# A change to a kernel

A Trainium2 kernel in Tile for eight cores. Each change is traced through the code before it is run; then its result is given, and at the end why.

## The inputs

From the reference program:

~~~python
D_MODEL = 1024
BATCH = 1
SEQ = 512
DEPTH = 2
HEAD_DIM = 64
N_HEADS = D_MODEL // HEAD_DIM
MOBA_HEADS = N_HEADS // 4
DIL_HEADS = N_HEADS - MOBA_HEADS
SB_HEAD_DIM = 128
SB_HEADS = D_MODEL // SB_HEAD_DIM
MOBA_BLOCK = 256
MOBA_TOPK = 3
DILATED_PAIRS = ((128, 1), (512, 4), (2048, 16))
Q_BLOCK = 128
SB_GROUP_BLOCKS = 8
SB_CUM = 64
FFN_DIM = ((8 * D_MODEL // 3 + 127) // 128) * 128
CONV_WIDTH = 3
ROPE_THETA = 10000.0
LN_EPS = 1e-5
N_EVEN = (DEPTH + 1) // 2
N_ODD = DEPTH // 2
DEEPNORM_ALPHA = (2 * DEPTH) ** 0.25
DEEPNORM_BETA = (8 * DEPTH) ** -0.25
kernel_name = "hybrid_moba_dilated_stickbreak_convffn"
_drawn_inputs = setup_float32
def setup_float32(seed: int = 0) -> dict:
    key = jax.random.key(0)
    ks = jax.random.split(key, 20)
    D, F = D_MODEL, FFN_DIM
    sd = D ** -0.5
    def qkv_weight(k0, n):
        a, b, c = jax.random.split(k0, 3)
        wq = jax.random.normal(a, (n, D, D), jnp.float32) * sd
        wk = jax.random.normal(b, (n, D, D), jnp.float32) * sd
        wv = jax.random.normal(c, (n, D, D), jnp.float32) * sd * DEEPNORM_BETA
        return jnp.concatenate([wq, wk, wv], axis=-1)
    return {
        "x": jax.random.normal(ks[0], (BATCH, SEQ, D), jnp.float32),
        "w_qkv_ab": qkv_weight(ks[1], N_EVEN),
        "w_o_ab": jax.random.normal(ks[2], (N_EVEN, D, D), jnp.float32) * sd * DEEPNORM_BETA,
        "w_qkv_c": qkv_weight(ks[3], N_ODD),
        "w_o_c": jax.random.normal(ks[4], (N_ODD, D, D), jnp.float32) * sd * DEEPNORM_BETA,
        "ln_mix_g": 1.0 + 0.02 * jax.random.normal(ks[5], (DEPTH, D), jnp.float32),
        "ln_mix_b": 0.02 * jax.random.normal(ks[6], (DEPTH, D), jnp.float32),
        "w_up": jax.random.normal(ks[7], (DEPTH, D, 2 * F), jnp.float32) * sd * DEEPNORM_BETA,
        "conv_w": jax.random.normal(ks[8], (DEPTH, CONV_WIDTH, 2 * F), jnp.float32) * CONV_WIDTH ** -0.5,
        "conv_b": 0.01 * jax.random.normal(ks[9], (DEPTH, 2 * F), jnp.float32),
        "w_down": jax.random.normal(ks[10], (DEPTH, F, D), jnp.float32) * F ** -0.5 * DEEPNORM_BETA,
        "ln_ffn_g": 1.0 + 0.02 * jax.random.normal(ks[11], (DEPTH, D), jnp.float32),
        "ln_ffn_b": 0.02 * jax.random.normal(ks[12], (DEPTH, D), jnp.float32),
    }
def setup_float32(seed=0):
    import zlib
    import numpy as np
    out = dict(_drawn_inputs(seed))
    spreads = {}
    factors = {'conv_b': 29.443}
    for name, (base, spread) in spreads.items():
        noise = np.random.default_rng([zlib.crc32(name.encode()), seed]).standard_normal(out[name].shape)
        drawn = base * np.exp(spread * noise) if base else spread * noise
        out[name] = __import__('jax').numpy.asarray(drawn.astype(out[name].dtype))
    for name, factor in factors.items():
        out[name] = (out[name] * factor).astype(out[name].dtype)
    return out
def setup_inputs():
    return {k: jnp.asarray(v).astype(jnp.bfloat16) for k, v in setup_float32(0).items()}
~~~

## The kernel

This version passes the check below. Parts that the changes do not touch are left out, as marked.

~~~python
import numpy as np
import ml_dtypes
from concourse import mybir, bass
import concourse.tile as tile
BF = mybir.dt.bfloat16
F32 = mybir.dt.float32
ACT = mybir.ActivationFunctionType
ALU = mybir.AluOpType
AX = mybir.AxisListType
G8 = [list(range(8))]
S, D, F = 512, 1024, 2816
FS = F // 8
ALPHA = float((2 * 2) ** 0.25)
EPS = 1e-5
NEG = -1.0e30
def input_shard_spec():
    return {}
def _tables():
    bf = ml_dtypes.bfloat16
    ident = np.eye(128, dtype=np.float32)
    rot = np.zeros((128, 128), np.float32)
    for h in range(2):
# ... lines 23 to 42 left out
    c = np.tile(np.cos(ang), (4, 1)).astype(np.float32)
    s = np.tile(np.sin(ang), (4, 1)).astype(np.float32)
    rope = np.stack([c, s], 1)
    return cst, masks, rope
def kernel(tc, ins, outs):
# ... lines 48 to 55 left out
    NOSYNC = mybir.DependencyInfo(mybir.DependencyClass.NoSync, mybir.DependencyReason.DATA)
    SYNC = mybir.DependencyInfo(mybir.DependencyClass.Sync, mybir.DependencyReason.DATA)
    with contextlib.ExitStack() as es:
        cp = es.enter_context(tc.sbuf_pool(name="const", bufs=1))
        wp = es.enter_context(tc.sbuf_pool(name="weights", bufs=1))
        ap = es.enter_context(tc.sbuf_pool(name="acts", bufs=1))
        w2p = es.enter_context(tc.sbuf_pool(name="work", bufs=2))
        w3p = es.enter_context(tc.sbuf_pool(name="work3", bufs=3))
        psu = [es.enter_context(tc.psum_pool(name=f"psu{h}", bufs=3)) for h in range(2)]
        pso = [es.enter_context(tc.psum_pool(name=f"pso{h}", bufs=1)) for h in range(2)]
        def psum_u(name, h, shape=(128, 512), dt=F32):
            return psu[h].tile(list(shape), dt, name=name, tag=f"u{h}")
        cst = cp.tile([128, 6, 128], BF, name="cst")
        xall = ap.tile([128, 2, 8 * 512], BF, name="xall", tag="xall")
        xn = xall[:, 0, :].rearrange("p (t d) -> p t d", t=4)
        xo = ap.tile([64, D], BF, name="xo")
        mask = cp.tile([128, 2, 512], BF, name="mask")
        rope = cp.tile([128, 2, 512], F32, name="rope")
# ... lines 74 to 76 left out
        pid = nc.sync.partition_id()
        wqkv, wo, wup, wdn = [None] * 2, [None] * 2, [None] * 2, [None] * 2
        def dma(after=None, **kw):
            d = nc.sync.dma_start(**kw)
            if after is not None:
                tc.add_manual_dep(d.ins, after.ins.name, SYNC, reason="load gate")
            return d
        def load_wqkv(l, after=None):
            src = ins["w_qkv_ab"] if l == 0 else ins["w_qkv_c"]
            w = wp.tile([128, 8, 3, 128], BF, name=f"wqkv{l}")
            for j in range(3):
                dma(after, out=w[:, :, j, :],
                    in_=src[0, :, bass.ds(pid * 128 + j * D, 128)].rearrange("(c p) n -> p c n", p=128))
            wqkv[l] = w
        def load_wo(l, after=None):
            src = ins["w_o_ab"] if l == 0 else ins["w_o_c"]
            w = wp.tile([128, 8, D], BF, name=f"wo{l}", tag=f"wo{l}")
            for h in range(4):
                dma(after, out=w[:, 2 * h:2 * h + 2, :],
                    in_=src[0, 256 * h:256 * h + 256, :].rearrange("(c p) n -> p c n", p=128))
            wo[l] = w
        def load_wup(l, j, after=None):
            if j == 0:
                wup[l] = wp.tile([128, 8, 2, FS], BF, name=f"wup{l}")
            dma(after, out=wup[l][:, :, j, :],
                in_=ins["w_up"][l, :, bass.ds(pid * FS + j * F, FS)].rearrange("(c p) n -> p c n", p=128))
        def load_wdn(l, after=None):
            w = wp.tile([128, 3, D], BF, name=f"wdn{l}")
            dma(after, out=w[:, 0:2, :], in_=ins["w_down"][l, bass.ds(pid * FS, 256), :].rearrange("(j p) d -> p j d", p=128))
            dma(after, out=w[0:96, 2, :], in_=ins["w_down"][l, bass.ds(pid * FS + 256, 96), :])
            wdn[l] = w
        pid_s = nc.gpsimd.partition_id()
        gbrow = cp.tile([2, D], BF, name="gbrow")
        nc.gpsimd.dma_start(out=gbrow[0:1, :], in_=ins["ln_ffn_g"][1:2, :])
        nc.gpsimd.dma_start(out=gbrow[1:2, :], in_=ins["ln_ffn_b"][1:2, :])
        prow = cp.tile([8, D], BF, name="prow")
        for i, n in enumerate(["ln_mix_g", "ln_mix_b", "ln_ffn_g", "ln_ffn_b"]):
            nc.gpsimd.dma_start(out=prow[2 * i:2 * i + 2, :], in_=ins[n][:, :])
        crow = cp.tile([16, FS], BF, name="crow")
        for j in range(2):
            nc.gpsimd.dma_start(out=crow[6 * j:6 * j + 6, :],
                in_=ins["conv_w"][:, :, bass.ds(pid_s * FS + j * F, FS)].rearrange("l j f -> (l j) f"))
            nc.gpsimd.dma_start(out=crow[12 + 2 * j:14 + 2 * j, :], in_=ins["conv_b"][:, bass.ds(pid_s * FS + j * F, FS)])
        load_wqkv(0)
        dma(out=rope[:], in_=rope_d[:, :, :])
        dma(out=mask[:], in_=mask_d[bass.ds(pid, 1), :, :, :].rearrange("o p a b -> (o p) a b"))
        for h in range(2):
            dma(out=xo[32 * h:32 * h + 32, :], in_=x_in[0, bass.ds(pid * 32 + 256 * h, 32), :])
        load_wo(0)
        load_wup(0, 0)
        load_wup(0, 1)
        dma(out=cst[:, 2:6, :], in_=cst_d[:, 2:6, :])
        ident = cst[:, 0, :]
        rot = cst[:, 1, :]
        tri = cst[:, 2, :]
        mones = cst[:, 3, :]
        strict = cst[:, 4, :]
        mean_w = cst[:, 5, :]
        one_t = cp.tile([128, 1], F32, name="one_t")
        lna_t = cp.tile([128, 1], F32, name="lna_t")
        nc.vector.memset(lna_t[:], float(np.log(ALPHA)))
        nc.vector.memset(one_t[:], 1.0)
        warm = cp.tile([128, 512], BF, name="warm")
        nc.vector.memset(warm[:], 0.0)
        vpad = ap.tile([128, 4, 4, 64], BF, name="vpad")
        nc.gpsimd.memset(vpad[:], 0.0)
        qpad = ap.tile([128, 2, 512], BF, name="qpad")
        nc.gpsimd.memset(qpad[:], 0.0)
        def warmup(n, name):
            ps = psum_u(f"warm_{name}", 0)
            for _ in range(n):
                nc.tensor.matmul(ps[:], lhsT=warm[:, 0:128], rhs=warm[:], start=True, stop=True)
        tab = {"pre": None, "name": None, "used": []}
        def table(name):
            if tab["name"] == name:
                return
            pre = nc.scalar.preload_act_table_set(name)
            for u in tab["used"]:
                tc.add_manual_dep(pre.ins, u.name, NOSYNC, reason="act table")
            tab.update(pre=pre, name=name, used=[])
        def act(o, i, func, **kw):
            table("silu_and_others" if func == ACT.Silu else "natural_log_exp_and_others")
            a_ = nc.scalar.activation(o, i, func, **kw)
            tc.add_manual_dep(a_.ins, tab["pre"].ins.name, NOSYNC, reason="act table")
            tab["used"].append(a_.ins)
            return a_
# ... lines 163 to 165 left out
        for c in range(8):
            pt = psum_u(f"xt{c}", c % 2, dt=BF)
            for t in range(4):
                nc.tensor.transpose(pt[:, t * 128:(t + 1) * 128], xn[:, t, c * 128:(c + 1) * 128], ident)
            if c % 2 == 0:
                nc.vector.tensor_copy(xT[:, c, :], pt[:])
            else:
                nc.scalar.copy(xT[:, c, :], pt[:])
        par = cp.tile([128, 8, 8], F32, name="par")
        cpm = cp.tile([128, 3, 16], F32, name="cpm")
        parb = cp.tile([128, 8, 8], BF, name="parb")
        gb = cp.tile([128, 8, 8, 32], BF, name="gb")
        ab = {i: cp.tile([128, 8, 32], F32, name=f"ab{i}") for i in (2, 3, 6)}
        ub = [ap.tile([128, 2, 514], BF, name=f"ub{c}") for c in range(3)]
        for c in range(3):
            nc.gpsimd.memset(ub[c][:, :, 0:2], 0.0)
        res0 = [ap.tile([128, 8, 32], F32, name=f"res0{h}") for h in range(2)]
        def setup_params():
            pt = psum_u("xo_t", 0, dt=BF)
            for c in range(8):
                nc.tensor.transpose(pt[:, c * 64:(c + 1) * 64], xo[:, c * 128:(c + 1) * 128], cst[0:64, 0, 0:64])
# ... lines 187 to 199 left out
            for i in range(8):
                nc.gpsimd.tensor_copy(gb[:, i, :, :], par[:, :, i:i + 1].broadcast_to([128, 8, 32]))
        def alpha_rows(i):
            nc.gpsimd.tensor_scalar(ab[i][:], par[:, :, i:i + 1].broadcast_to([128, 8, 32]), ALPHA, None, op0=ALU.mult)
        dgt = {}
        def conv_diags(l):
            c, n = 2, 96
            for j in range(2):
                for i in range(3):
                    d = cp.tile([128, 128], BF, name=f"dt{l}{j}{i}")
                    nc.vector.tensor_scalar(d[0:n, 0:n], ident[0:n, 0:n], cpm[0:n, c, 6 * j + 3 * l + i:6 * j + 3 * l + i + 1],
                                            None, op0=ALU.mult)
                    dgt[l, c, j, i] = d
        wrows = {}
        def weight_rows(name, w, gi, tiles):
            width = tiles[-1][1] + tiles[-1][2]
            t = cp.tile([2, width], BF, name=f"wr_{name}")
# ... lines 217 to 223 left out
            cols = w2p.tile([128, 16], BF, name=f"wcs_{name}", tag="wcs")
# ... lines 225 to 238 left out
        UPT = [((j, slice(c * 128, min(c * 128 + 128, FS))), j * FS + c * 128, 128 if c < 2 else 96)
               for j in range(2) for c in range(3)]
        QKT = [((j,), j * 128, 128) for j in range(3)]
        def exchange(dst, src, st, **pat):
            with tc.collective(replica_groups=G8, shared_outs=[dst], sems=1, stream=st) as cc:
                (r,) = cc.sems
                inc = cc.remote_dma_broadcast_einops(dst, src, remote_sem=r, **pat)
                cc.wait_inc(r, inc, acquire=[dst])
                return cc.last_trigger
        def a2a(dst, src, st):
            return exchange(dst, src, st, rearrange="R p S f -> S p R f")
        def allgather(dst, src, st):
            return exchange(dst, src, st, repeat="R p f -> S p R f")
        STR = ["sa", "sb"]
        STT = ["ta", "tb"]
        def stats(tag, yb, m_ps):
            sq = w2p.tile([128, 256], BF, name=f"sq_{tag}", tag="ln_sq")
# ... lines 256 to 261 left out
            nm = w2p.tile([128, 32], F32, name=f"nm_{tag}", tag="ln_nm")
            v = w2p.tile([128, 32], F32, name=f"v_{tag}", tag="ln_v")
            nc.vector.tensor_scalar(nm[:], st[:, 0:32], -1.0, None, op0=ALU.mult)
            nc.scalar.activation(v[:], st[:, 0:32], ACT.Square)
            nc.vector.tensor_tensor(v[:], st[:, 32:64], v[:], op=ALU.subtract)
            nc.vector.tensor_scalar(v[:], v[:], 0.0, EPS, op0=ALU.max, op1=ALU.add)
            act(v[:], v[:], ACT.Ln)
            return nm, v
        def norm_send(tag, h, m_ps, rx, gi, bi, last=False):
            yb = w2p.tile([128, 256], BF, name=f"yb_{tag}", tag="ln_yb")
            yg = w2p.tile([128, 256], BF, name=f"yg_{tag}", tag="ln_yg")
            xg = w2p.tile([128, 8, 8, 32], BF, name=f"xg_{tag}", tag="xg")
            rxf = rx[:].rearrange("p a b -> p (a b)")
            with tc.high_priority(offset=300):
                nc.vector.tensor_tensor(yb[:], rxf, m_ps[:, 0:256], op=ALU.add)
                yg_op = nc.vector.tensor_tensor(yg[:], yb[:], gb[:, gi, :, :].rearrange("p a b -> p (a b)"), op=ALU.mult)
            trig = allgather(xg[:].rearrange("p r c t -> p r (c t)"), yg[:], STR[h])
            yf = None
            if not last:
                yf = w2p.tile([128, 8, 32], F32, name=f"yf_{tag}", tag="ln_yf")
                with tc.issue_after(yg_op.ins):
                    nc.vector.tensor_tensor(yf[:].rearrange("p a b -> p (a b)"), rxf, m_ps[:, 0:256], op=ALU.add)
            return dict(tag=tag, h=h, m_ps=m_ps, gi=gi, bi=bi, yb=yb, yf=yf, xg=xg, trig=trig)
        def norm_stats(n):
            tag, h = n["tag"], n["h"]
            sg = w2p.tile([128, 8, 48], F32, name=f"sg_{tag}", tag="lsg")
            msg = w2p.tile([128, 48], F32, name=f"msg_{tag}", tag="msg")
            with tc.high_priority(offset=300):
                nm, v = stats(tag, n["yb"], n["m_ps"])
                act(msg[:, 0:32], v[:], ACT.Exp, scale=-0.5)
                act(msg[:, 32:48].bitcast(BF), v[:], ACT.Exp, scale=0.5)
                nc.vector.tensor_copy(msg[0:1, 32:48].bitcast(BF), nm[0:1, :])
            n["trig"] = allgather(sg[:], msg[:], STT[h])
            if n["yf"] is not None:
                ars = w2p.tile([128, 32], F32, name=f"ars_{tag}", tag="ln_ars")
                act(ars[:], v[:], ACT.Exp, scale=-0.5, bias=lna_t[:])
                n.update(nm=nm, ars=ars)
            return n["xg"], sg
        def residual(n, after):
            tag, h, yf = n["tag"], n["h"], n["yf"]
            rn = w2p.tile([128, 8, 32], F32, name=f"rn_{tag}", tag=f"ln_rn{h}")
            bc = [128, 8, 32]
            with tc.issue_after(after.ins):
                nc.gpsimd.tensor_tensor(yf[:], yf[:], n["nm"][:].unsqueeze(1).broadcast_to(bc), op=ALU.add)
                nc.gpsimd.tensor_tensor(yf[:], yf[:], n["ars"][:].unsqueeze(1).broadcast_to(bc), op=ALU.mult)
                nc.gpsimd.tensor_tensor(yf[:], yf[:], gb[:, n["gi"], :, :], op=ALU.mult)
                nc.gpsimd.tensor_tensor(rn[:], yf[:], ab[n["bi"]][:], op=ALU.add)
            return rn
        def rstd_of(sg, n=128):
            return sg[0:n, :, 0:32]
        def out_proj(l, h, o_ps, res):
            oT = w2p.tile([128, 256], BF, name=f"oT{l}{h}", tag="oT")
            nc.vector.tensor_copy(oT[:, 0:128], o_ps[:, 0:128])
            nc.scalar.copy(oT[:, 128:256], o_ps[:, 128:256])
            oA = w2p.tile([128, 8, 32], BF, name=f"oA{l}{h}", tag="oA")
            trig = a2a(oA[:], oT[:].rearrange("p (s f) -> p s f", s=8), STR[h])
            return oA, trig
        def out_mm(l, h, oA):
            m_ps = pso[h].tile([128, 512], F32, name=f"m{l}{h}", tag="o")
            for c in range(8):
                for r in range(8):
                    nc.tensor.matmul(m_ps[:, c * 32:(c + 1) * 32], lhsT=wo[l][:, r, c * 128:(c + 1) * 128], rhs=oA[:, r, :],
                                     start=(r == 0), stop=(r == 7))
            return m_ps
        def keep_warm(ps, n):
            for _ in range(n):
                nc.tensor.matmul(ps[:, 0:128], lhsT=warm[:, 0:128], rhs=warm[:, 0:128], start=True, stop=True,
                                 skip_group_check=True)
        ups = {}
        def up_mm(l, h, c, xs, js=(0, 1)):
            n = 128 if c < 2 else 96
            if 0 in js:
                if c == 0:
                    ups[l, h, "hT"] = w2p.tile([128, 3, 256], BF, name=f"hT{l}{h}", tag="hT")
                if (l, h, c) not in ups:
                    ups[l, h, c] = psum_u(f"up{l}{h}_{c}", h)
            ps = ups[l, h, c]
            for j in js:
                for k in range(8):
                    nc.tensor.matmul(ps[0:n, j * 256:(j + 1) * 256], lhsT=wup[l][:, k, j, c * 128:c * 128 + n],
                                     rhs=xs["xg"][:, :, k, :], start=(j == 0 and k == 0), stop=False, skip_group_check=True)
        def conv_taps(l, c, j):
            n = 128 if c < 2 else 96
            i = 6 * j + 3 * l
            return [cpm[0:n, c, i + t:i + t + 1] for t in range(3)], cpm[0:n, c, 12 + 2 * j + l:13 + 2 * j + l]
        def up_norm(l, h, c, sg):
            n = 128 if c < 2 else 96
            ps = ups[l, h, c]
            u = ub[c]
            for j in range(2):
                nc.tensor.matmul(ps[0:n, j * 256:(j + 1) * 256],
                                 lhsT=wrows[f"up{l}"][:, j * FS + c * 128:j * FS + c * 128 + n],
                                 rhs=sg[0:2, :, 32:48].bitcast(BF), start=False, stop=True, skip_group_check=True)
            nc.vector.tensor_tensor(u[0:n, :, 2 + 256 * h:258 + 256 * h].rearrange("p j (r t) -> p j r t", r=8),
                                    ps[0:n, :].rearrange("p (j r t) -> p j r t", j=2, r=8),
                                    rstd_of(sg, n).unsqueeze(1).broadcast_to([n, 2, 8, 32]), op=ALU.mult)
        def conv_vec(l, h, c):
            n = 128 if c < 2 else 96
            cvs = []
            for j in range(2):
                (w0, w1, w2), b = conv_taps(l, c, j)
                us = [ub[c][0:n, j, 256 * h + i:256 * h + i + 256] for i in range(3)]
                t = w3p.tile([128, 256], F32, name=f"ct{l}{h}{c}{j}", tag="ct")
                nc.scalar.activation(t[0:n, :], us[2], ACT.Identity, scale=w2, bias=b)
                nc.vector.scalar_tensor_tensor(t[0:n, :], us[1], w1, t[0:n, :], op0=ALU.mult, op1=ALU.add)
                if j == 0:
                    nc.vector.scalar_tensor_tensor(t[0:n, :], us[0], w0, t[0:n, :], op0=ALU.mult, op1=ALU.add)
                else:
                    o = w3p.tile([128, 256], BF, name=f"cv{l}{h}{c}", tag="cc")
                    nc.vector.scalar_tensor_tensor(o[0:n, :], us[0], w0, t[0:n, :], op0=ALU.mult, op1=ALU.add)
                    t = o
                cvs.append(t)
            ups[l, h, c, "cv"] = cvs
        def conv_silu(l, h, c):
            n = 128 if c < 2 else 96
            cvs = ups[l, h, c, "cv"]
            g = w3p.tile([128, 256], BF, name=f"sg{l}{h}_{c}", tag="sg")
            act(g[0:n, :], cvs[0][0:n, :], ACT.Silu)
            nc.vector.tensor_tensor(ups[l, h, "hT"][0:n, c, :], cvs[1][0:n, :], g[0:n, :], op=ALU.mult)
        def conv_pe(l, h, c):
            n = 128 if c < 2 else 96
            ps = ups[l, h, c]
            cvs = []
            for j in range(2):
                o = ps[0:n, j * 256:(j + 1) * 256]
                for i in range(3):
                    nc.tensor.matmul(o, lhsT=dgt[l, c, j, i][0:n, 0:n], rhs=ub[c][0:n, j, 256 * h + i:256 * h + i + 256],
                                     start=(i == 0), stop=(i == 2))
                cvs.append(o)
            g = w3p.tile([128, 256], BF, name=f"sg{l}{h}_{c}", tag="sg")
            act(g[0:n, :], cvs[0], ACT.Silu, bias=conv_taps(l, c, 0)[1])
            nc.vector.scalar_tensor_tensor(ups[l, h, "hT"][0:n, c, :], cvs[1], conv_taps(l, c, 1)[1], g[0:n, :],
                                           op0=ALU.add, op1=ALU.mult)
        def ffn_down(l, h):
            hT = ups[l, h, "hT"]
            sb = w2p.tile([128, 8, 8, 32], BF, name=f"sb{l}{h}", tag="sb")
            rb = w2p.tile([128, 8, 8, 32], BF, name=f"rb{l}{h}", tag="rb")
            for c2 in range(4):
                if c2 == 2:
                    yield None
                ps = psum_u(f"dn{l}{h}_{c2}", h)
                for ci in range(2):
                    c = 2 * c2 + ci
                    for j in range(3):
                        n = 128 if j < 2 else 96
                        nc.tensor.matmul(ps[:, ci * 256:(ci + 1) * 256], lhsT=wdn[l][0:n, j, c * 128:(c + 1) * 128],
                                         rhs=hT[0:n, j, :], start=(j == 0), stop=(j == 2))
                with tc.high_priority(offset=300):
                    src = ps[:].rearrange("p (c s t) -> p s c t", c=2, s=8)
                    if c2 % 2 == 0:
                        nc.scalar.copy(sb[:, :, 2 * c2:2 * c2 + 2, :], src)
                    else:
                        nc.vector.tensor_copy(sb[:, :, 2 * c2:2 * c2 + 2, :], src)
            trig = a2a(rb[:].rearrange("p r c t -> p r (c t)"), sb[:].rearrange("p s c t -> p s (c t)"), STR[h])
            yield rb, trig
        def ffn_reduce(l, h, rb):
            m_ps = pso[h].tile([128, 512], F32, name=f"f{l}{h}", tag="o")
            for r in range(8):
                nc.tensor.matmul(m_ps[:, 0:256], lhsT=ident, rhs=rb[:, r, :, :].rearrange("p c t -> p (c t)"),
                                 start=(r == 0), stop=(r == 7))
            return m_ps
        def proj0(j):
            ps = psum_u(f"qk{j}", j)
            for k in range(8):
                nc.tensor.matmul(ps[:], lhsT=wqkv[0][:, k, j, :], rhs=xT[:, k, :], start=(k == 0), stop=(k == 7))
            c1 = w2p.tile([128, 512], BF, name=f"rc{j}", tag="spt")
            s1 = w2p.tile([128, 512], BF, name=f"rs{j}", tag="a")
            nc.vector.tensor_tensor(c1[:], ps[:], rope[:, 0, :], op=ALU.mult)
            nc.vector.tensor_tensor(s1[:], ps[:], rope[:, 1, :], op=ALU.mult)
            return c1, s1
        def rope_mm(j, cs):
            p2 = psum_u(f"rp{j}", j)
            nc.tensor.matmul(p2[:], lhsT=ident, rhs=cs[0][:], start=True, stop=False)
            nc.tensor.matmul(p2[:], lhsT=rot, rhs=cs[1][:], start=False, stop=True)
            return p2
        kT = ap.tile([128, 512], BF, name="kT")
# ... lines 438 to 450 left out
        nmx = cp.tile([128, 8], F32, name="nmx")
        sm = cp.tile([128, 8], F32, name="sm")
        rs = cp.tile([128, 8], F32, name="rsm")
        def attn0(hf):
            o_ps = pso[hf].tile([128, 512], F32, name=f"oT0_{hf}", tag="o")
            qts = (0, 1) if hf == 0 else (2, 3)
            Ps, dgs = {}, {}
            for h in range(2):
                for qt in qts:
                    W = (qt + 1) * 128
# ... lines 461 to 468 left out
                    P = ap.tile([128, 512], BF, name=f"P{h}{qt}", tag=f"P{h}{qt}")
                    act(P[:, 0:W], s_ps[:, 0:W], ACT.Exp, bias=nmx[:, i:i + 1], accum_out=sm[:, i:i + 1])
                    nc.vector.reciprocal(rs[:, i:i + 1], sm[:, i:i + 1])
                    dg = ap.tile([128, 128], BF, name=f"dg{h}{qt}")
# ... lines 473 to 475 left out
        def attn0_pv(hf, st_):
# ... lines 477 to 479 left out
            def pv():
                h, kb, o0, PT = late.pop(0)
                nc.tensor.matmul(o_ps[:, o0:256], lhsT=vpad[:, kb, 2 * h:2 * h + 2, :].rearrange("p a b -> p (a b)"),
                                 rhs=PT[:, o0:256], start=(h == 0 and kb == 0), stop=(h == 1 and kb == nk - 1),
                                 skip_group_check=True)
            for h in range(2):
                for kb in range(nk):
# ... lines 487 to 492 left out
                    PT = w3p.tile([128, 256], BF, name=f"PT{hf}{h}{kb}", tag="cc")
# ... lines 494 to 512 left out
        m_a = out_mm(0, 0, oAa)
        na = norm_send("m00", 0, m_a, res0[0], 0, 2)
        rows0 = weight_rows("up0", wup[0], 0, UPT)
        next(rows0)
        xa = norm_stats(na)
        m_b = out_mm(0, 1, oAb)
        nb = norm_send("m01", 1, m_b, res0[1], 0, 2)
        conv_diags(0)
        def ffn(l, na, xa, mid1, mid2):
            mid1()
            nb, xb = mid2()
            conv_silu(l, 0, 0)
            up_norm(l, 0, 1, xa[1])
            conv_vec(l, 0, 1)
            conv_silu(l, 0, 1)
            up_mm(l, 0, 2, na)
            up_norm(l, 0, 2, xa[1])
            up_mm(l, 1, 0, nb)
            conv_pe(l, 0, 2)
            up_norm(l, 1, 0, xb[1])
            conv_vec(l, 1, 0)
            conv_silu(l, 1, 0)
            up_mm(l, 1, 1, nb)
            up_norm(l, 1, 1, xb[1])
            conv_vec(l, 1, 1)
            conv_silu(l, 1, 1)
            dn = ffn_down(l, 0)
            next(dn)
            pa, ta = next(dn)
            up_mm(l, 1, 2, nb)
            up_norm(l, 1, 2, xb[1])
            return pa, ta
        box = {}
        def mid1_0():
            up_mm(0, 0, 0, na, (0,))
            next(rows0)
            box["xb"] = norm_stats(nb)
            up_mm(0, 0, 0, na, (1,))
            next(rows0)
            box["ra"] = residual(na, nb["trig"])
            box["rb"] = residual(nb, nb["trig"])
            load_wdn(0, after=nb["trig"])
            load_wqkv(1, after=nb["trig"])
            load_wo(1, after=nb["trig"])
            load_wup(1, 0, after=nb["trig"])
            up_norm(0, 0, 0, xa[1])
            conv_vec(0, 0, 0)
            up_mm(0, 0, 1, na)
        pa, trig_pa = ffn(0, na, xa, mid1_0, lambda: (nb, box["xb"]))
        load_wup(1, 1, after=trig_pa)
# ... lines 563 to 565 left out
        m_a = ffn_reduce(0, 0, pa)
        alpha_rows(6)
        na = norm_send("f00", 0, m_a, box["ra"], 4, 6)
        dn = ffn_down(0, 1)
        next(dn)
        xa = norm_stats(na)
        pb, trig_pb = next(dn)
        next(rowsq)
        qT1 = ap.tile([128, 512], BF, name="qT1", tag="P00")
        kT1 = ap.tile([128, 512], BF, name="kT1", tag="P10")
        v1 = ap.tile([128, 4, 128], BF, name="v1", tag="P01")
        vT1 = ap.tile([128, 512], BF, name="vT1", tag="P11")
        def qkv1_mm(h, xg, j, ps=None):
            if ps is None:
                ps = psum_u(f"qkv1_{h}{j}", h)
            for k in range(8):
                nc.tensor.matmul(ps[:, 0:256], lhsT=wqkv[1][:, k, j, :], rhs=xg[:, :, k, :], start=(k == 0), stop=False)
            return ps
        def qkv1_norm(h, ps3, sg):
            cs = slice(256 * h, 256 * h + 256)
            for j in (2, 0, 1):
                ps = ps3[j]
                nc.tensor.matmul(ps[:, 0:256], lhsT=wrows["qkv"][:, j * 128:(j + 1) * 128], rhs=sg[0:2, :, 32:48].bitcast(BF),
                                 start=False, stop=True)
                dst = (qT1, kT1, vT1)[j][:, cs].rearrange("p (r t) -> p r t", r=8)
                src = ps[:, 0:256].rearrange("p (r t) -> p r t", r=8)
                if j == 0:
                    nc.vector.scalar_tensor_tensor(dst, src, float(128 ** -0.5), rstd_of(sg), op0=ALU.mult, op1=ALU.mult)
                else:
                    nc.vector.tensor_tensor(dst, src, rstd_of(sg), op=ALU.mult)
        def v1_transpose(h):
            pv1 = psum_u(f"v1p{h}", h, dt=BF)
            for t in range(2):
                nc.tensor.transpose(pv1[:, t * 128:(t + 1) * 128], vT1[:, (2 * h + t) * 128:(2 * h + t + 1) * 128], ident)
            nc.vector.tensor_copy(v1[:, 2 * h:2 * h + 2, :].rearrange("p a b -> p (a b)"), pv1[:, 0:256])
        def attn1_z(hf):
            Q0 = 256 * hf
            groups = [[1, 0]] if hf == 0 else [[3, 2], [1, 0]]
            o_ps = pso[hf].tile([128, 512], F32, name=f"oT1_{hf}", tag="o")
            zs, spans, sps = [], {}, []
            for gi, g in enumerate(groups):
                z = psum_u(f"z{hf}{gi}", hf)
                off = 0
                for n_, kb in enumerate(g):
                    q0 = max(Q0, kb * 128)
                    wd = Q0 + 256 - q0
                    spans[kb] = (gi, off, q0, wd)
                    diag = kb * 128 >= Q0
                    if diag:
                        nc.tensor.matmul(z[:, off:off + 128], lhsT=ident, rhs=strict, start=(n_ == 0), stop=False,
                                         skip_group_check=True)
                    nc.tensor.matmul(z[:, off:off + wd], lhsT=kT1[:, kb * 128:kb * 128 + 128], rhs=qT1[:, q0:q0 + wd],
                                     start=(n_ == 0 and not diag), stop=True, skip_group_check=True)
                    off += wd
                zs.append((z, off))
                mn = w2p.tile([128, 512], F32, name=f"mn{hf}{gi}", tag="mn")
                nc.vector.tensor_scalar(mn[:, 0:off], z[:, 0:off], 40.0, None, op0=ALU.min)
                act(mn[:, 0:off], mn[:, 0:off], ACT.Exp)
                act(mn[:, 0:off], mn[:, 0:off], ACT.Ln, bias=one_t[:])
                spt = w2p.tile([128, 512], BF, name=f"sp{hf}{gi}", tag="spt")
                nc.vector.tensor_tensor(spt[:, 0:off], mn[:, 0:off], z[:, 0:off], op=ALU.max)
                sps.append(spt)
            return dict(hf=hf, Q0=Q0, groups=groups, o=o_ps, zs=zs, spans=spans, sps=sps, a=[])
        def attn1_cum(t, gi):
# ... lines 630 to 639 left out
            a = w2p.tile([128, 512], BF, name=f"a{hf}{gi}", tag="a")
            act(a[:, 0:Wt], z[:, 0:Wt], ACT.Exp)
            t["a"].append(a)
        def attn1_av(t, gi):
            for kb in t["groups"][gi]:
                _, off, q0, wd = t["spans"][kb]
                nc.tensor.matmul(t["o"][:, q0 - t["Q0"]:256], lhsT=v1[:, kb, :], rhs=t["a"][gi][:, off:off + wd],
                                 start=(gi == 0 and kb == t["groups"][0][0]), stop=(kb == 0), skip_group_check=True)
        qa = [qkv1_mm(0, na["xg"], j) for j in range(3)]
        qkv1_norm(0, qa, xa[1])
        m_b = ffn_reduce(0, 1, pb)
        nb = norm_send("f01", 1, m_b, box["rb"], 4, 6)
# ... lines 652 to 655 left out
        xb = norm_stats(nb)
        ra = residual(na, nb["trig"])
        rb = residual(nb, nb["trig"])
        rows1 = weight_rows("up1", wup[1], 1, UPT)
        next(rows1)
        next(rows1)
        keep_warm(q0, 14)
        attn1_cum(ta, 0)
        next(rows1)
        attn1_av(ta, 0)
        oAa, _ = out_proj(1, 0, ta["o"], None)
        qb = [qkv1_mm(1, nb["xg"], j, q0 if j == 0 else None) for j in range(3)]
        conv_diags(1)
        alpha_rows(3)
        qkv1_norm(1, qb, xb[1])
        m_a = out_mm(1, 0, oAa)
        na = norm_send("m10", 0, m_a, ra, 1, 3)
        load_wdn(1, after=na["trig"])
        v1_transpose(1)
        tb = attn1_z(1)
        ups[1, 0, 0] = psum_u("up10_0", 0)
        keep_warm(ups[1, 0, 0], 6)
        xa = norm_stats(na)
        keep_warm(ups[1, 0, 0], 26)
        attn1_cum(tb, 0)
        up_mm(1, 0, 0, na, (0,))
        attn1_cum(tb, 1)
        attn1_av(tb, 0)
        up_mm(1, 0, 0, na, (1,))
        attn1_av(tb, 1)
        oAb, _ = out_proj(1, 1, tb["o"], None)
        def mid1_1():
            up_norm(1, 0, 0, xa[1])
            conv_vec(1, 0, 0)
            up_mm(1, 0, 1, na)
            m_b = out_mm(1, 1, oAb)
            box["nb"] = norm_send("m11", 1, m_b, rb, 1, 3)
        def mid2_1():
            nb = box["nb"]
            ups[1, 0, 2] = psum_u("up10_2", 0)
            keep_warm(ups[1, 0, 2], 22)
            xb = norm_stats(nb)
            box["ra"] = residual(na, nb["trig"])
            box["rb"] = residual(nb, nb["trig"])
            return nb, xb
        pa, _ = ffn(1, na, xa, mid1_1, mid2_1)
        xcs, outs_ps = {}, {}
        def finish_mm(h, n, banks):
            xc = w2p.tile([128, 8, 256], BF, name=f"xc{h}", tag="sb")
            xg = n["xg"]
            for tt in range(2):
                nc.vector.tensor_copy(xc[:, :, tt * 128:(tt + 1) * 128].rearrange("p c (r t) -> p c r t", r=4),
                                      xg[:, 4 * tt:4 * tt + 4, :, :].rearrange("p r c t -> p c r t"))
            xcs[h] = xc, [finish_t(h, q, xc) for q in range(banks)]
        def finish_t(h, q, xc):
            tt, dd = q // 2, q % 2
            po = outs_ps.pop((h, q), None)
            if po is None:
                po = psum_u(f"out{h}{q}", h if tt == 0 else 0)
            for i in range(4):
                nc.tensor.matmul(po[:, i * 128:(i + 1) * 128], lhsT=xc[:, 4 * dd + i, tt * 128:(tt + 1) * 128], rhs=ident,
                                 start=(i == 0), stop=False, skip_group_check=True)
            return po
        def finish(h, sg):
            xc, pos = xcs[h]
            rows = w2p.tile([2, 256], BF, name=f"rows{h}", tag="oT")
            rr = w2p.tile([1, 256], F32, name=f"rr{h}", tag="ln_rn0")
            rt = cp.tile([128, 2], F32, name=f"rt{h}")
            on = w2p.tile([128, 2, D], BF, name=f"on{h}", tag="rb")
            nc.vector.tensor_copy(rr[:].rearrange("p (r t) -> p r t", r=8), sg[0:1, :, 0:32])
            nc.scalar.copy(rows[:].rearrange("p (r t) -> p r t", r=8), sg[0:2, :, 32:48].bitcast(BF))
            pr = pso[h].tile([128, 512], F32, name=f"rt_ps{h}", tag="o")
            for t2 in range(2):
                nc.tensor.matmul(pr[:, t2:t2 + 1], lhsT=rr[:, t2 * 128:(t2 + 1) * 128], rhs=one_t[0:1, :], start=True, stop=True)
            nc.vector.tensor_copy(rt[:], pr[:, 0:2])
            for q in range(4):
                tt, dd = q // 2, q % 2
                if q >= len(pos):
                    pos.append(finish_t(h, q, xc))
                po = pos[q]
                nc.tensor.matmul(po[:], lhsT=rows[:, tt * 128:(tt + 1) * 128], rhs=gbrow[:, dd * 512:(dd + 1) * 512],
                                 start=False, stop=True, skip_group_check=True)
                dst = on[:, tt, dd * 512:(dd + 1) * 512]
                if dd == 0:
                    nc.scalar.mul(dst, po[:], rt[:, tt:tt + 1])
                else:
                    nc.vector.tensor_scalar(dst, po[:], rt[:, tt:tt + 1], None, op0=ALU.mult)
                t0 = 256 * h + 128 * tt
                nc.sync.dma_start(out=out[0, t0:t0 + 128, dd * 512:(dd + 1) * 512], in_=dst)
        conv_pe(1, 1, 2)
        m_a = ffn_reduce(1, 0, pa)
        na = norm_send("f10", 0, m_a, box["ra"], 5, 7, last=True)
        dn = ffn_down(1, 1)
        next(dn)
        xa = norm_stats(na)
        pb, _ = next(dn)
        outs_ps[0, 0] = psum_u("out00", 0)
        keep_warm(outs_ps[0, 0], 18)
        finish_mm(0, na, 3)
        outs_ps[1, 0] = psum_u("out10", 1)
        keep_warm(outs_ps[1, 0], 14)
        m_b = ffn_reduce(1, 1, pb)
        nb = norm_send("f11", 1, m_b, box["rb"], 5, 7, last=True)
        keep_warm(outs_ps[1, 0], 10)
        xb = norm_stats(nb)
        keep_warm(outs_ps[1, 0], 8)
        finish(0, xa[1])
        keep_warm(outs_ps[1, 0], 18)
        finish_mm(1, nb, 4)
        finish(1, xb[1])
~~~

## The check

Each version is built for the chip and then run in the instruction-level simulator with its race detector on. The run must end, and the outputs must be finite and agree with the reference within bounds. A version can fail by a data race, a semaphore race, a deadlock, NaN or inf, wrong values, a read of memory that it has not written, or a refusal by the build. The simulator fills memory that was never written with NaN and refuses most reads of bytes that still belong to an earlier tile. Tile gives a tile its slot at its first write; tiles of one tag take their slots in the order in which the code first writes them, while other ready work may be reordered; a deadlock over slots is found when the kernel is built.

## Change 1, to the kernel above

~~~diff
--- before.py
+++ after.py
@@ -126,6 +126,12 @@
         load_wup(0, 0)
         load_wup(0, 1)
         dma(out=cst[:, 2:6, :], in_=cst_d[:, 2:6, :])
+        gbm = cp.tile([2, 128], BF, name="gbm")
+        gfo = cp.tile([1, 128], BF, name="gfo")
+        own = bass.ds(pid * 128, 128)
+        dma(out=gbm[0:1, :], in_=ins["ln_mix_g"][1:2, own])
+        dma(out=gbm[1:2, :], in_=ins["ln_mix_b"][1:2, own])
+        dma(out=gfo[:], in_=ins["ln_ffn_g"][1:2, own])
         ident = cst[:, 0, :]
         rot = cst[:, 1, :]
         tri = cst[:, 2, :]
@@ -175,7 +181,7 @@
         cpm = cp.tile([128, 3, 16], F32, name="cpm")
         parb = cp.tile([128, 8, 8], BF, name="parb")
         gb = cp.tile([128, 8, 8, 32], BF, name="gb")
-        ab = {i: cp.tile([128, 8, 32], F32, name=f"ab{i}") for i in (2, 3, 6)}
+        ab = {i: cp.tile([128, 8, 32], F32, name=f"ab{i}") for i in (2, 6)}
         ub = [ap.tile([128, 2, 514], BF, name=f"ub{c}") for c in range(3)]
         for c in range(3):
             nc.gpsimd.memset(ub[c][:, :, 0:2], 0.0)
@@ -201,6 +207,9 @@
                 nc.gpsimd.tensor_copy(gb[:, i, :, :], par[:, :, i:i + 1].broadcast_to([128, 8, 32]))
         def alpha_rows(i):
             nc.gpsimd.tensor_scalar(ab[i][:], par[:, :, i:i + 1].broadcast_to([128, 8, 32]), ALPHA, None, op0=ALU.mult)
+        eps_t = cp.tile([128, 1], F32, name="eps_t")
+        nc.gpsimd.memset(eps_t[:], EPS)
+        gown = cp.tile([128, 128], BF, name="gown")
         dgt = {}
         def conv_diags(l):
             c, n = 2, 96
@@ -270,7 +279,8 @@
         def norm_send(tag, h, m_ps, rx, gi, bi, last=False):
             yb = w2p.tile([128, 256], BF, name=f"yb_{tag}", tag="ln_yb")
             yg = w2p.tile([128, 256], BF, name=f"yg_{tag}", tag="ln_yg")
-            xg = w2p.tile([128, 8, 8, 32], BF, name=f"xg_{tag}", tag="xg")
+            xg = w2p.tile([128, 8, 264], BF, name=f"xg_{tag}", tag="xg")
+            xg = xg[:].rearrange("p a b -> p (a b)")[:, 0:2048].rearrange("p (r c t) -> p r c t", r=8, c=8)
             rxf = rx[:].rearrange("p a b -> p (a b)")
             with tc.high_priority(offset=300):
                 nc.vector.tensor_tensor(yb[:], rxf, m_ps[:, 0:256], op=ALU.add)
@@ -414,10 +424,58 @@
                         nc.vector.tensor_copy(sb[:, :, 2 * c2:2 * c2 + 2, :], src)
             trig = a2a(rb[:].rearrange("p r c t -> p r (c t)"), sb[:].rearrange("p s c t -> p s (c t)"), STR[h])
             yield rb, trig
+        def ffn_down_tok(l, h):
+            hT = ups[l, h, "hT"]
+            sb = w2p.tile([128, 8, 2, 128], BF, name=f"sb{l}{h}", tag="sb")
+            rb = w2p.tile([128, 8, 256], BF, name=f"rb{l}{h}", tag="rb")
+            for q in range(4):
+                tt, dd = q // 2, q % 2
+                if q == 2:
+                    yield None
+                ps = psum_u(f"dn{l}{h}_{q}", h)
+                for j in range(3):
+                    n = 128 if j < 2 else 96
+                    nc.tensor.matmul(ps[:], lhsT=hT[0:n, j, tt * 128:(tt + 1) * 128],
+                                     rhs=wdn[l][0:n, j, dd * 512:(dd + 1) * 512], start=(j == 0), stop=(j == 2))
+                with tc.high_priority(offset=300):
+                    src = ps[:].rearrange("p (s f) -> p s f", s=4)
+                    if q % 2 == 0:
+                        nc.scalar.copy(sb[:, 4 * dd:4 * dd + 4, tt, :], src)
+                    else:
+                        nc.vector.tensor_copy(sb[:, 4 * dd:4 * dd + 4, tt, :], src)
+            trig = a2a(rb[:], sb[:].rearrange("p s a b -> p s (a b)"), STR[h])
+            yield rb, trig
+        def resid_tok(h, n, sg, after):
+            xw = w2p.tile([128, 8, 1, 32], BF, name=f"xw{h}", tag="oA")
+            rows = w2p.tile([2, 256], BF, name=f"rrow{h}", tag="ln_yg")
+            rr = w2p.tile([1, 256], F32, name=f"rr{h}", tag=f"ln_rn{h}")
+            rt = cp.tile([128, 2], F32, name=f"rxt{h}")
+            rx = cp.tile([128, 2, 128], F32, name=f"rx{h}")
+            with tc.issue_after(after.ins):
+                nc.gpsimd.tensor_copy(xw[:], n["xg"][:, :, bass.ds(pid_s, 1), :])
+                nc.gpsimd.tensor_copy(rows[:].rearrange("p (r t) -> p r t", r=8), sg[0:2, :, 32:48].bitcast(BF))
+                nc.gpsimd.tensor_copy(rr[:].rearrange("p (r t) -> p r t", r=8), sg[0:1, :, 0:32])
+            ps = pso[h].tile([128, 512], F32, name=f"rxp{h}", tag="o")
+            xf = xw[:].rearrange("p r o t -> p (r o t)")
+            for tt in range(2):
+                o = ps[:, tt * 128:(tt + 1) * 128]
+                nc.tensor.matmul(o, lhsT=xf[:, tt * 128:(tt + 1) * 128], rhs=ident, start=True, stop=False, skip_group_check=True)
+                nc.tensor.matmul(o, lhsT=rows[:, tt * 128:(tt + 1) * 128], rhs=gbm[:], start=False, stop=True,
+                                 skip_group_check=True)
+                nc.tensor.matmul(ps[:, 256 + tt:257 + tt], lhsT=rr[:, tt * 128:(tt + 1) * 128], rhs=one_t[0:1, :],
+                                 start=True, stop=True, skip_group_check=True)
+            if h == 0:
+                nc.tensor.matmul(ps[:, 384:512], lhsT=mones[0:1, :], rhs=gfo[:], start=True, stop=True, skip_group_check=True)
+                nc.vector.tensor_scalar(gown[:], ps[:, 384:512], -1.0, None, op0=ALU.mult)
+            nc.vector.tensor_scalar(rt[:], ps[:, 256:258], ALPHA, None, op0=ALU.mult)
+            for tt in range(2):
+                nc.vector.tensor_scalar(rx[:, tt, :], ps[:, tt * 128:(tt + 1) * 128], rt[:, tt:tt + 1], None, op0=ALU.mult)
+            return rx
         def ffn_reduce(l, h, rb):
             m_ps = pso[h].tile([128, 512], F32, name=f"f{l}{h}", tag="o")
             for r in range(8):
-                nc.tensor.matmul(m_ps[:, 0:256], lhsT=ident, rhs=rb[:, r, :, :].rearrange("p c t -> p (c t)"),
+                src = rb[:, r, :, :].rearrange("p c t -> p (c t)") if l == 0 else rb[:, r, :]
+                nc.tensor.matmul(m_ps[:, 0:256], lhsT=ident, rhs=src,
                                  start=(r == 0), stop=(r == 7))
             return m_ps
         def proj0(j):
@@ -536,11 +594,15 @@
             up_norm(l, 1, 1, xb[1])
             conv_vec(l, 1, 1)
             conv_silu(l, 1, 1)
-            dn = ffn_down(l, 0)
+            if l == 1:
+                box["rx0"] = resid_tok(0, na, xa[1], nb["trig"])
+            dn = ffn_down(l, 0) if l == 0 else ffn_down_tok(l, 0)
             next(dn)
             pa, ta = next(dn)
             up_mm(l, 1, 2, nb)
             up_norm(l, 1, 2, xb[1])
+            if l == 1:
+                box["rx1"] = resid_tok(1, nb, xb[1], nb["trig"])
             return pa, ta
         box = {}
         def mid1_0():
@@ -666,10 +728,9 @@
         oAa, _ = out_proj(1, 0, ta["o"], None)
         qb = [qkv1_mm(1, nb["xg"], j, q0 if j == 0 else None) for j in range(3)]
         conv_diags(1)
-        alpha_rows(3)
         qkv1_norm(1, qb, xb[1])
         m_a = out_mm(1, 0, oAa)
-        na = norm_send("m10", 0, m_a, ra, 1, 3)
+        na = norm_send("m10", 0, m_a, ra, 1, 3, last=True)
         load_wdn(1, after=na["trig"])
         v1_transpose(1)
         tb = attn1_z(1)
@@ -689,49 +750,73 @@
             conv_vec(1, 0, 0)
             up_mm(1, 0, 1, na)
             m_b = out_mm(1, 1, oAb)
-            box["nb"] = norm_send("m11", 1, m_b, rb, 1, 3)
+            box["nb"] = norm_send("m11", 1, m_b, rb, 1, 3, last=True)
         def mid2_1():
             nb = box["nb"]
             ups[1, 0, 2] = psum_u("up10_2", 0)
             keep_warm(ups[1, 0, 2], 22)
             xb = norm_stats(nb)
-            box["ra"] = residual(na, nb["trig"])
-            box["rb"] = residual(nb, nb["trig"])
             return nb, xb
         pa, _ = ffn(1, na, xa, mid1_1, mid2_1)
-        xcs, outs_ps = {}, {}
-        def finish_mm(h, n, banks):
-            xc = w2p.tile([128, 8, 256], BF, name=f"xc{h}", tag="sb")
-            xg = n["xg"]
+        outs_ps = {}
+        def tok_send(h, m_ps, rx):
+            y = w2p.tile([128, 2, 128], BF, name=f"y{h}", tag="ln_yb")
+            sq = w2p.tile([128, 2, 128], BF, name=f"ysq{h}", tag="ln_sq")
+            msg = w2p.tile([128, 264], BF, name=f"ymsg{h}", tag="ymsg")
+            ya = w2p.tile([128, 8, 264], BF, name=f"ya{h}", tag="xg")
+            sums = msg[:, 256:264].bitcast(F32)
+            with tc.high_priority(offset=300):
+                for tt in range(2):
+                    nc.vector.scalar_tensor_tensor(y[:, tt, :], m_ps[:, tt * 128:(tt + 1) * 128], 1.0, rx[:, tt, :],
+                                                   op0=ALU.mult, op1=ALU.add, accum_out=sums[:, tt:tt + 1])
+                    nc.scalar.activation(sq[:, tt, :], y[:, tt, :], ACT.Square, accum_out=sums[:, 2 + tt:3 + tt])
+                nc.vector.tensor_tensor(msg[:, 0:256].rearrange("p (a b) -> p a b", a=2), y[:],
+                                        gown[:].unsqueeze(1).broadcast_to([128, 2, 128]), op=ALU.mult)
+            allgather(ya[:], msg[:], STR[h])
+            return ya
+        def finish_mm(h, ya):
+            pos = []
+            for q in range(4):
+                tt, dd = q // 2, q % 2
+                po = outs_ps.pop((h, q), None)
+                if po is None:
+                    po = psum_u(f"out{h}{q}", h if tt == 0 else 0)
+                nc.tensor.matmul(po[:].rearrange("p (r f) -> p r f", r=4), lhsT=ident,
+                                 rhs=ya[:, 4 * dd:4 * dd + 4, tt * 128:(tt + 1) * 128],
+                                 start=True, stop=False, skip_group_check=True)
+                pos.append(po)
+                if h == 0 and q == 2:
+                    break
+            return pos
+        def finish_rows(h, ya):
+            ss = cp.tile([128, 4], F32, name=f"ss{h}")
+            d = cp.tile([128, 2], F32, name=f"sd{h}")
+            rt = cp.tile([128, 2], F32, name=f"rt{h}")
+            sr = cp.tile([128, 2, 2], BF, name=f"sr{h}")
+            rows = cp.tile([2, 256], BF, name=f"rows{h}")
+            nc.vector.tensor_reduce(ss[:], ya[:, :, 256:264].bitcast(F32).rearrange("p r k -> p k r"), axis=AX.X, op=ALU.add)
+            nc.vector.scalar_tensor_tensor(d[:], ss[:, 0:2], -1.0 / D, ss[:, 0:2], op0=ALU.mult, op1=ALU.mult)
+            nc.vector.tensor_tensor(d[:], d[:], ss[:, 2:4], op=ALU.add)
+            nc.vector.tensor_scalar(d[:], d[:], 0.0, 1.0 / D, op0=ALU.max, op1=ALU.mult)
+            act(d[:], d[:], ACT.Ln, bias=eps_t[:])
+            nc.vector.tensor_scalar(sr[:, :, 0], ss[:, 0:2], -1.0 / D, None, op0=ALU.mult)
+            act(sr[:, :, 1], d[:], ACT.Exp, scale=0.5)
+            act(rt[:], d[:], ACT.Exp, scale=-0.5)
+            pr = pso[h].tile([128, 1024], BF, name=f"rt_ps{h}", tag="o")
             for tt in range(2):
-                nc.vector.tensor_copy(xc[:, :, tt * 128:(tt + 1) * 128].rearrange("p c (r t) -> p c r t", r=4),
-                                      xg[:, 4 * tt:4 * tt + 4, :, :].rearrange("p r c t -> p c r t"))
-            xcs[h] = xc, [finish_t(h, q, xc) for q in range(banks)]
-        def finish_t(h, q, xc):
-            tt, dd = q // 2, q % 2
-            po = outs_ps.pop((h, q), None)
-            if po is None:
-                po = psum_u(f"out{h}{q}", h if tt == 0 else 0)
-            for i in range(4):
-                nc.tensor.matmul(po[:, i * 128:(i + 1) * 128], lhsT=xc[:, 4 * dd + i, tt * 128:(tt + 1) * 128], rhs=ident,
-                                 start=(i == 0), stop=False, skip_group_check=True)
-            return po
-        def finish(h, sg):
-            xc, pos = xcs[h]
-            rows = w2p.tile([2, 256], BF, name=f"rows{h}", tag="oT")
-            rr = w2p.tile([1, 256], F32, name=f"rr{h}", tag="ln_rn0")
-            rt = cp.tile([128, 2], F32, name=f"rt{h}")
+                nc.tensor.transpose(pr[0:2, tt * 128:(tt + 1) * 128], sr[:, tt, :], ident)
+            nc.vector.tensor_copy(rows[:], pr[0:2, 0:256])
+            return rows, rt
+        def finish(h, ya, pos, rows, rt):
             on = w2p.tile([128, 2, D], BF, name=f"on{h}", tag="rb")
-            nc.vector.tensor_copy(rr[:].rearrange("p (r t) -> p r t", r=8), sg[0:1, :, 0:32])
-            nc.scalar.copy(rows[:].rearrange("p (r t) -> p r t", r=8), sg[0:2, :, 32:48].bitcast(BF))
-            pr = pso[h].tile([128, 512], F32, name=f"rt_ps{h}", tag="o")
-            for t2 in range(2):
-                nc.tensor.matmul(pr[:, t2:t2 + 1], lhsT=rr[:, t2 * 128:(t2 + 1) * 128], rhs=one_t[0:1, :], start=True, stop=True)
-            nc.vector.tensor_copy(rt[:], pr[:, 0:2])
             for q in range(4):
                 tt, dd = q // 2, q % 2
                 if q >= len(pos):
-                    pos.append(finish_t(h, q, xc))
+                    po = psum_u(f"out{h}{q}", 0)
+                    nc.tensor.matmul(po[:].rearrange("p (r f) -> p r f", r=4), lhsT=ident,
+                                     rhs=ya[:, 4 * dd:4 * dd + 4, tt * 128:(tt + 1) * 128],
+                                     start=True, stop=False, skip_group_check=True)
+                    pos.append(po)
                 po = pos[q]
                 nc.tensor.matmul(po[:], lhsT=rows[:, tt * 128:(tt + 1) * 128], rhs=gbrow[:, dd * 512:(dd + 1) * 512],
                                  start=False, stop=True, skip_group_check=True)
@@ -744,22 +829,20 @@
                 nc.sync.dma_start(out=out[0, t0:t0 + 128, dd * 512:(dd + 1) * 512], in_=dst)
         conv_pe(1, 1, 2)
         m_a = ffn_reduce(1, 0, pa)
-        na = norm_send("f10", 0, m_a, box["ra"], 5, 7, last=True)
-        dn = ffn_down(1, 1)
+        ya = tok_send(0, m_a, box["rx0"])
+        dn = ffn_down_tok(1, 1)
         next(dn)
-        xa = norm_stats(na)
         pb, _ = next(dn)
         outs_ps[0, 0] = psum_u("out00", 0)
-        keep_warm(outs_ps[0, 0], 18)
-        finish_mm(0, na, 3)
+        keep_warm(outs_ps[0, 0], 10)
+        pos0 = finish_mm(0, ya)
+        rows, rt = finish_rows(0, ya)
         outs_ps[1, 0] = psum_u("out10", 1)
-        keep_warm(outs_ps[1, 0], 14)
+        keep_warm(outs_ps[1, 0], 10)
         m_b = ffn_reduce(1, 1, pb)
-        nb = norm_send("f11", 1, m_b, box["rb"], 5, 7, last=True)
-        keep_warm(outs_ps[1, 0], 10)
-        xb = norm_stats(nb)
-        keep_warm(outs_ps[1, 0], 8)
-        finish(0, xa[1])
-        keep_warm(outs_ps[1, 0], 18)
-        finish_mm(1, nb, 4)
-        finish(1, xb[1])
+        yb = tok_send(1, m_b, box["rx1"])
+        finish(0, ya, pos0, rows, rt)
+        keep_warm(outs_ps[1, 0], 40)
+        pos1 = finish_mm(1, yb)
+        rows, rt = finish_rows(1, yb)
+        finish(1, yb, pos1, rows, rt)
~~~

### Trace

1. Hunks in order.
- Loads: `gbm` [2,128], `gfo` [1,128], sliced by `own` on the sync queue.
- `ab` loses key 3.
- `eps_t` and `gown` are new const tiles.
- The `xg` tile becomes [128,8,264], with a 2048-column view as before.
- `ffn_down_tok` (tags sb, rb, u{h}) and `resid_tok` (tags oA, ln_yg, ln_rn{h}, o) are new; `ffn_reduce` branches on `l`.
- `ffn` calls these at l == 1.
- `alpha_rows(3)` and the two layer-1 residuals go; `last=True` is set on m10 and m11.
- `tok_send`, `finish_mm`, `finish_rows` and `finish` replace the old tail (tags ln_yb, ln_sq, ymsg, xg, u, o, rb).
- The tail is reordered, and the stats gathers for f10 and f11 go.

2. Does anything still use `ab[3]`? `norm_send` only stores `bi`, and `ab[n["bi"]]` appears only in `residual`. The remaining calls have bi 2 (m00, m01) and 6 (f00, f01). With `last=True`, `yf` is None and `norm_stats` skips `ars` and the `n.update` of `nm` and `ars`; only `residual` reads those entries. No lookup breaks.

3. The `xg` view: 8*264 = 2112 columns, of which 0:2048 becomes r=8, c=8, t=32. The gather fills all 2048, and readers index `[:, :, k, :]` inside it. The last 64 columns of an activation tile are never read. When `ya` takes the slot, the gather writes [128,8,264] from `msg` [128,264]. Is `msg` full? Columns 0:256 come from the `gown` multiply; 256:264 as F32 is four words: `sums[:, tt:tt+1]` gives 0 and 1, `sums[:, 2 + tt:3 + tt]` gives 2 and 3. All bytes have a writer before the send, and the byte offset 512 is a multiple of 4.

4. `ffn_down_tok` by hand. q=0: tt=0, dd=0, ps[tok, 0:512] = hT[:, j, 0:128].T @ wdn[:, j, 0:512] over j with K = 128, 128, 96. `src` is [128,4,128], to sb[:, 0:4, 0, :]. q=1 fills sb[:, 4:8, 0, :]; q=3 fills sb[:, 4:8, 1, :]. All 8*2*128 entries are written. Destination s gets features 128s..128s+127, and its rb[:, r, tt*128+f] holds core r's partial sum. `ffn_reduce` adds rb[:, r, :] over r = 0..7 into 256 columns, with start at r=0 and stop at r=7. Indices agree with `rx[:, tt, :]`.

5. `resid_tok`: xg[p, r, c, t] is feature c*128+p and token 32r+t. `bass.ds(pid_s, 1)` picks c = core number, on the engine that owns `pid_s`; offset 32*pid, at most 224, stays in the view. xf[:, 0:128] with ident gives [token, own feature] of y*g. The rows are -mean and sd, as `norm_stats` writes (`nm` over row 0, exp(0.5 ln v) below), against gbm rows g and b. Times rstd times ALPHA this is ALPHA*LN(y). `own` starts at pid*128, the same features.

6. Do the several starts in the one `rxp` bank spoil a sum? The Trainium skill on PSUM says a first matmul clears written-bits over the whole bank on its quadrants, not data. Order is o0 start, o0 add, column 256 start, o1 start, o1 add, column 257 start, 384:512 start. Each adding matmul directly follows its own start, so its bits are set, and later starts only clear bits of finished columns. TensorE writes land in issue order per the same page. The suspicion fails.

7. Is the GpSimd work legal? `xw`, `rows` and `rr` are SBUF-to-SBUF copies; PSUM is read by VectorE. Inputs `xg` and `sg` come from collectives that `wait_inc(..., acquire=[dst])` closes, and Tile tracks the readers. `mones[0:1, :]` and `gfo` both start at partition 0. The value of `mones` is in left-out `_tables`; the factor -1.0 gives +g if it holds minus ones, and that cannot be checked here.

8. Slots. pso[0] (one buffer): m10, rxp0, f10, rt_ps0. m10's readers are yb's add and the stats, both earlier; rxp0's are the VectorE scalings; f10's are the `tok_send` reads. pso[1]: m11, rxp1, f11, rt_ps1 likewise. oA: xw0 follows oA10 (read by `out_mm(1, 0)`), xw1 follows oA11. ln_yg: rrow0 and rrow1 follow yg m10 and m11. ln_rn{h}: rr follows rn_m0{h}, which layer 0 has consumed. No tile waits on a later reader.

9. Tail banks. u0: out00, out01, out02 fill three buffers; `break` comes after the append, so pos0 has length 3. `finish(0)` reads and frees out00 at q=0, and q=3 takes out03. Then `finish_mm(1)` takes out10 (reserved), out11 in u1, out12 and out13 in u0 after out01 and out02, both read in `finish(0)`, which precedes it. xg: ya0 follows m10 and ya1 follows m11, whose readers (`up_mm`, `resid_tok`) are all earlier. rb: on0 follows rb10, on1 follows rb11. No cycle appears.

10. xw0 and xw1 read m10 and m11 gathers, whose triggers precede because the copies read the gathered `xg`, which Tile tracks; `issue_after(after.ins)` puts the copies behind nb's stats trigger as well. The next trigger, the dn10 exchange, needs those finished gathers. Peers have sent them by program order; likely no cross-core loop.

11. `finish_rows` arithmetic. `tensor_reduce` over r on [128,4,8] F32 (row step 528 bytes = 132 words) gives sum0, sum1, sq0, sq1. d = sumsq - sum²/D, clamped, over D; Ln with eps; sr = (-mean, sd); rt = rstd. Transposing [128,2] gives pr[0:2, 128 columns], bf16, unit step, even count, so each element lands at its address. Output is (y*g - mean*g + sd*b)*rstd, correct with gbrow (g, b). bf16 rounding is of the same order as the removed bf16 exchange. `act` keeps the Ln and Exp table set, and Square relies on being in the active set, as the Trainium skill notes for cheap functions only in general; `stats` issues it in the same form.

12. `tok_send` legality: one PSUM input (`m_ps`), one SBUF input (`rx`), F32 accumulator outputs; the `gown` multiply has two SBUF inputs starting at partition 0. `gown` is written in `resid_tok(0)`, before `tok_send(0)` in program order, and Tile orders the read after it.

13. Space: new const bytes are about 256+256+256+2048+1024 plus small ones, less 1024 for ab3; ymsg adds 1056 and xg 256. Growth is some 4 KiB; left-out tiles prevent a full total. Printed tiles come to roughly 202 KB before it, under about 212,800 bytes.

14. Weighing: no certain fault and no possible one stands. The riskiest new access is the dynamic read `n["xg"][:, :, bass.ds(pid_s, 1), :]` of a remotely written tile, closed by `cc.wait_inc(r, inc, acquire=[dst])`. Left open are the sign of `mones` and builder acceptance of the bitcast accumulators. The forecast is a pass.

Verdict before the run: it passes the check (chance of passing: 80 in 100).

### Result

The version produced NaN or inf.

~~~text
concourse.bass_interp.WorkerFailure: Worker process crashed during simulation: 2 (exit code 1), 3 (exit code 1), 5 (exit code 1), 7 (exit code 1), 8 (exit code 1)
Worker 2 raised bass_rust.NonfiniteError: ymsg0_2079 has 2 nan elements, 0.005918560606060606%
(The other workers' errors are in this exception's `raised`, and on stderr.)
~~~

## Trying a fix

Worker 2 reports 2 NaN elements in `ymsg0`, 0.0059186%: 2 of 128 * 264 = 33792, so it counts bf16 elements. The other workers' messages are not printed. In `tok_send`, `msg` is BF, yet `sums = msg[:, 256:264].bitcast(F32)` puts four fp32 sums in each partition. Read as bf16, a sum's low half holds arbitrary mantissa bits; about 1 in 256 looks like NaN, and 512 sums give about 2. The likely point of complaint is the send's read as BF. The change's BF declaration of `msg` sets it off, and `ya` repeats the slip. The repair types both as F32 and bitcasts only the bf16 payload, as `norm_stats` does: a word of two finite bf16 values is finite fp32, because its exponent comes from the upper one.

~~~diff
--- before.py
+++ after.py
@@ -763,7 +763,7 @@
             y = w2p.tile([128, 2, 128], BF, name=f"y{h}", tag="ln_yb")
             sq = w2p.tile([128, 2, 128], BF, name=f"ysq{h}", tag="ln_sq")
-            msg = w2p.tile([128, 264], BF, name=f"ymsg{h}", tag="ymsg")
-            ya = w2p.tile([128, 8, 264], BF, name=f"ya{h}", tag="xg")
-            sums = msg[:, 256:264].bitcast(F32)
+            msg = w2p.tile([128, 132], F32, name=f"ymsg{h}", tag="ymsg")
+            ya = w2p.tile([128, 8, 132], F32, name=f"ya{h}", tag="xg")
+            sums = msg[:, 128:132]
             with tc.high_priority(offset=300):
                 for tt in range(2):
@@ -771,5 +771,5 @@
                                                    op0=ALU.mult, op1=ALU.add, accum_out=sums[:, tt:tt + 1])
                     nc.scalar.activation(sq[:, tt, :], y[:, tt, :], ACT.Square, accum_out=sums[:, 2 + tt:3 + tt])
-                nc.vector.tensor_tensor(msg[:, 0:256].rearrange("p (a b) -> p a b", a=2), y[:],
+                nc.vector.tensor_tensor(msg[:, 0:128].bitcast(BF).rearrange("p (a b) -> p a b", a=2), y[:],
                                         gown[:].unsqueeze(1).broadcast_to([128, 2, 128]), op=ALU.mult)
             allgather(ya[:], msg[:], STR[h])
@@ -783,5 +783,5 @@
                     po = psum_u(f"out{h}{q}", h if tt == 0 else 0)
                 nc.tensor.matmul(po[:].rearrange("p (r f) -> p r f", r=4), lhsT=ident,
-                                 rhs=ya[:, 4 * dd:4 * dd + 4, tt * 128:(tt + 1) * 128],
+                                 rhs=ya[:, 4 * dd:4 * dd + 4, tt * 64:(tt + 1) * 64].bitcast(BF),
                                  start=True, stop=False, skip_group_check=True)
                 pos.append(po)
@@ -795,5 +795,5 @@
             sr = cp.tile([128, 2, 2], BF, name=f"sr{h}")
             rows = cp.tile([2, 256], BF, name=f"rows{h}")
-            nc.vector.tensor_reduce(ss[:], ya[:, :, 256:264].bitcast(F32).rearrange("p r k -> p k r"), axis=AX.X, op=ALU.add)
+            nc.vector.tensor_reduce(ss[:], ya[:, :, 128:132].rearrange("p r k -> p k r"), axis=AX.X, op=ALU.add)
             nc.vector.scalar_tensor_tensor(d[:], ss[:, 0:2], -1.0 / D, ss[:, 0:2], op0=ALU.mult, op1=ALU.mult)
             nc.vector.tensor_tensor(d[:], d[:], ss[:, 2:4], op=ALU.add)
@@ -815,5 +815,5 @@
                     po = psum_u(f"out{h}{q}", 0)
                     nc.tensor.matmul(po[:].rearrange("p (r f) -> p r f", r=4), lhsT=ident,
-                                     rhs=ya[:, 4 * dd:4 * dd + 4, tt * 128:(tt + 1) * 128],
+                                     rhs=ya[:, 4 * dd:4 * dd + 4, tt * 64:(tt + 1) * 64].bitcast(BF),
                                      start=True, stop=False, skip_group_check=True)
                     pos.append(po)
~~~

Sums are then declared and sent as fp32, and each payload word takes its exponent from a finite bf16, so no false NaN remains. `msg` still has 528 bytes per partition and `ya` 4224, so space and slots do not change. Bitcasting a three-dimensional slice already works for `sg`. The remaining risks lie behind the first send: tag `xg` now mixes dtypes, and the sign of `mones`, the tail's values and its bank order have not been shown correct by the run. Chance of passing: 85 in 100.

The patched version passed the check.

The run confirms that no NaN is reported with `msg` and `ya` typed F32, and that mixed dtypes in tag `xg` and the tail's values pass; the patched version was not run on a chip. The bytes, sums and order are those of the failing version, so the patch only quiets the check. It gives up nothing of the change. No run tested the `ya` hunks apart from the `msg` hunk.

## Why change 1 failed

The rule that decides is the checker's, shown by the message and the passing run: it judges a message in the dtype in which its tile is declared and sent, here the same one. A low fp32 half reads as bf16 NaN for 254 of 65536 patterns. Before the change, `norm_stats` sent an F32 `msg` with bf16 pairs inside, which protected the message.

On a chip the gather would move the same bytes and the F32 view would return the same sums, so only the checker objects.

The trace in hindsight. Step 3 went wrong. It asked "Is `msg` full?", counted the writers of columns 256:264 and checked the 4-byte alignment. It assumed that bytes which are written and aligned are harmless under the declared dtype.

Step 11 again followed the sums in `ya` only through the F32 view. Step 14 came nearest, leaving open "builder acceptance of the bitcast accumulators", but the question was the bit patterns, not acceptance. Its statement that no possible fault stands was false.

The printed code held the contrast: `msg[:, 32:48].bitcast(BF)` in `norm_stats` nests the dtypes the other way round, and no step compared the two. Counting the 512 low half-words on each core against 254 bad patterns of 65536 gives about two per core, so a failure on most cores could have been forecast if those bits are spread evenly.

To carry over. When a change packs two dtypes into one message tile, read every word in the dtype in which the tile is declared and sent: fp32 values in a bf16 tile can show NaN in their low halves under a finiteness check, while finite bf16 pairs in an fp32 tile cannot.
